# A change to a kernel

A Trainium2 kernel in Tile. Each change is traced through the code before it is run; then its result is given, and at the end why.

## The inputs

From the reference program:

~~~python
D_MODEL = 1024
BATCH = 1
SEQ = 128
DEPTH = 4
DEC_BATCH = 1
DEC_SEQ = 256
PAST_LEN = 128
GRID_W = 64
N_MIXERS = 3
N_LRU_LAYERS = (DEPTH + 2) // 3
N_SC_LAYERS = (DEPTH + 1) // 3
N_POOL_LAYERS = DEPTH // 3
D_RNN = D_MODEL
N_LRU_BLOCKS = 16
LRU_BLOCK = D_RNN // N_LRU_BLOCKS
LRU_CONV_W = 4
LRU_PAD_L = 2
LRU_PAD_R = 1
LRU_C = 8.0
SC_CONV_W = 3
POOL_WINDOWS = (2, 4, 8, 16)
N_POOL_GROUPS = 4
POOL_GROUP = D_MODEL // N_POOL_GROUPS
D_FF = 4 * D_MODEL
ALPHA = (2.0 * DEPTH) ** 0.25
BETA = (8.0 * DEPTH) ** -0.25
LN_EPS = 1e-5
kernel_name = 'hybrid_rglru_shortconv_pool_diffusion_step'
_drawn_inputs = setup_inputs
def setup_inputs(seed: int = 0) -> dict:
    key = jax.random.key(seed)
    ks = jax.random.split(key, 32)
    f32 = jnp.float32
    def nrm(k, shape, s):
        return jax.random.normal(k, shape, f32) * s
    u = jax.random.uniform(ks[20], (N_LRU_LAYERS, 2, D_RNN), f32, minval=0.9, maxval=0.999)
    sig = u ** (1.0 / LRU_C)
    lam = jnp.log(sig) - jnp.log1p(-sig)
    return {
        'x_prompt': nrm(ks[0], (BATCH, SEQ, D_MODEL), 1.0),
        'x_sample': nrm(ks[1], (DEC_BATCH, DEC_SEQ, D_MODEL), 1.0),
        'state_lru': nrm(ks[2], (DEC_BATCH, N_LRU_LAYERS, 2, D_RNN), 0.5),
        'c': nrm(ks[3], (DEC_BATCH, D_MODEL), 1.0),
        'c_ctx': nrm(ks[4], (D_MODEL,), 1.0),
        'w_mod': nrm(ks[5], (DEPTH, D_MODEL, 6 * D_MODEL), D_MODEL ** -0.5),
        'b_mod': nrm(ks[6], (DEPTH, 6 * D_MODEL), 0.02),
        'ln_g': 1.0 + nrm(ks[7], (DEPTH, 2, D_MODEL), 0.02),
        'ln_b': nrm(ks[8], (DEPTH, 2, D_MODEL), 0.02),
        'mlp_w1': nrm(ks[9], (DEPTH, D_MODEL, D_FF), D_MODEL ** -0.5),
        'mlp_b1': nrm(ks[10], (DEPTH, D_FF), 0.02),
        'mlp_w2': nrm(ks[11], (DEPTH, D_FF, D_MODEL), BETA * D_FF ** -0.5),
        'mlp_b2': nrm(ks[12], (DEPTH, D_MODEL), 0.02),
        'lru_w_in': nrm(ks[13], (N_LRU_LAYERS, D_MODEL, 2 * D_RNN), D_MODEL ** -0.5),
        'lru_conv_w': nrm(ks[14], (N_LRU_LAYERS, LRU_CONV_W, D_RNN), LRU_CONV_W ** -0.5),
        'lru_conv_b': nrm(ks[15], (N_LRU_LAYERS, D_RNN), 0.02),
        'lru_w_a': nrm(ks[16], (N_LRU_LAYERS, 2, N_LRU_BLOCKS, LRU_BLOCK, LRU_BLOCK), LRU_BLOCK ** -0.5),
        'lru_b_a': nrm(ks[17], (N_LRU_LAYERS, 2, D_RNN), 0.02),
        'lru_w_x': nrm(ks[18], (N_LRU_LAYERS, 2, N_LRU_BLOCKS, LRU_BLOCK, LRU_BLOCK), LRU_BLOCK ** -0.5),
        'lru_b_x': nrm(ks[19], (N_LRU_LAYERS, 2, D_RNN), 0.02),
        'lru_lambda': lam,
        'lru_w_out': nrm(ks[21], (N_LRU_LAYERS, D_RNN, D_MODEL), BETA * D_RNN ** -0.5),
        'sc_w_in': nrm(ks[22], (N_SC_LAYERS, D_MODEL, 3 * D_MODEL), D_MODEL ** -0.5),
        'sc_conv_w': nrm(ks[23], (N_SC_LAYERS, SC_CONV_W, D_MODEL), SC_CONV_W ** -0.5),
        'sc_w_out': nrm(ks[24], (N_SC_LAYERS, D_MODEL, D_MODEL), BETA * D_MODEL ** -0.5),
        'pool_w': nrm(ks[25], (N_POOL_LAYERS, N_POOL_GROUPS, POOL_GROUP, POOL_GROUP), BETA * POOL_GROUP ** -0.5),
        'pool_scale': 1.0 + nrm(ks[26], (N_POOL_LAYERS, D_MODEL), 0.1),
    }
def setup_inputs(seed=0):
    import zlib
    import numpy as np
    out = dict(_drawn_inputs(seed))
    spreads = {}
    factors = {'mlp_b1': 4.834, 'mlp_b2': 3.475, 'lru_b_a': 8.0, 'lru_b_x': 8.0, 'pool_scale': 3.84}
    for name, (base, spread) in spreads.items():
        noise = np.random.default_rng([zlib.crc32(name.encode()), seed]).standard_normal(out[name].shape)
        drawn = base * np.exp(spread * noise) if base else spread * noise
        out[name] = __import__('jax').numpy.asarray(drawn.astype(out[name].dtype))
    for name, factor in factors.items():
        out[name] = (out[name] * factor).astype(out[name].dtype)
    return out
~~~

## The kernel

This version passes the check below. Parts that the changes do not touch are left out, as marked.

~~~python
import heapq
import math
from contextlib import ExitStack
import numpy as np
import concourse.bass as bass
import concourse.tile as tile
from concourse import mybir
from concourse._compat import with_exitstack
F32 = mybir.dt.float32
F32R = mybir.dt.float32r
I32 = mybir.dt.int32
AF = mybir.ActivationFunctionType
ALU = mybir.AluOpType
P = 128
D = 1024
C = D // P
DEPTH = 4
TP = 128
TS = 256
T = TP + TS
DFF = 4 * D
ALPHA = (2.0 * DEPTH) ** 0.25
LN_EPS = 1e-5
GRID_W = 64
WINDOWS = (2, 4, 8, 16)
CONDS = ((0, TP), (TP, T))
LG = 388
LB = 392
LRU_SEG = ((0, TP, 0), (TP + 3, TP + 3 + TS, TP))
HG = 392
SCB = T + 3
PG = T + 8
PBUF = T + 24
BLK = 16
def ktouter(ms, kts):
    return [(k, m) for k in kts for m in ms]
def mouter(ms, kts):
    return [(k, m) for m in ms for k in kts]
K8 = list(range(8))
ORD_W1A = ktouter(range(4), K8) + mouter(range(4, 16), K8)
ORD_W1B = mouter(range(16, 32), K8)
ORD_W2 = [mouter(range(8), range(16 * h, 16 * h + 16)) for h in range(2)]
ORD_LIN = ktouter([8, 9, 0, 1], K8) + mouter([10, 11, 2, 3, 12, 13, 4, 5, 14, 15, 6, 7], K8)
_early, _late = range(6), (6, 7)
ORD_LOUT = (
    mouter(range(5), _early)
    + mouter([0], _late)
    + mouter([5], _early)
    + mouter([1, 2], _late)
    + mouter([6], _early)
    + mouter([3, 4, 5, 6], _late)
    + mouter([7], K8)
)
SC_M = [m for c in range(8) for m in (8 + c, 16 + c, c)]
ORD_SCIN = ktouter(SC_M[:4], K8) + mouter(SC_M[4:], K8)
ORD_OUT = mouter(range(8), K8)
ORD_POOL = [(2 * g + k, 2 * g + m) for g in range(4) for m in range(2) for k in range(2)]
SH1, SC1, G1, SH2, SC2, G2 = range(6)
ORD_MOD_PE = [
# ... lines 60 to 67 left out
ORD_MOD_DVE = [[(l, s) for s in (SH1, SC1, SC2)] for l in (1, 2, 3)]
MOD_PE = {v: i for i, v in enumerate(ORD_MOD_PE)}
MOD_DVE = {v: i for i, v in enumerate(sum(ORD_MOD_DVE, []))}
PCOLS = {}
# ... lines 72 to 94 left out
NPAR = _n
NEARLY = PCOLS["pos"][1]
NSCR = 12 * LB
RAW_BUFS = 4
W_BUFS = 4
@with_exitstack
def backbone_kernel(ctx, tc, xT, par, wmod0, wmodp, wmodv, w1, w2, lin, lgate, lout, scin, scout, poolw, y_out, st_out):
    nc = tc.nc
    act, vec, gp, pe = nc.scalar, nc.vector, nc.gpsimd, nc.tensor
    const = ctx.enter_context(tc.tile_pool(name="const", bufs=1))
    rawp = ctx.enter_context(tc.tile_pool(name="rawp", bufs=RAW_BUFS))
    wp = ctx.enter_context(tc.tile_pool(name="wp", bufs=W_BUFS))
    hidp = ctx.enter_context(tc.tile_pool(name="hidp", bufs=16))
    hp = ctx.enter_context(tc.tile_pool(name="hp", bufs=1))
    scr = ctx.enter_context(tc.tile_pool(name="scr", bufs=1))
    tmpp = ctx.enter_context(tc.tile_pool(name="tmpp", bufs=9))
    psp = ctx.enter_context(tc.tile_pool(name="psp", bufs=8, space=bass.MemoryType.PSUM))
    uid = [0]
    def nm(s):
        uid[0] += 1
        return f"{s}_{uid[0]}"
    def acc():
        return psp.tile([P, 512], F32, tag="acc", name=nm("acc"))
    def tmp(n=T):
        return tmpp.tile([P, LB], F32, tag="tmp", name=nm("tmp"))[:, :n]
    def cst(n, name, dt=F32):
        return const.tile([P, n], dt, tag=name, name=name)
    items = []
    def X(fn):
        items.append(("x", fn))
    def G(ap, fn):
        items.append(("g", ap, fn))
    def W(ap, tiles):
        raw = ["raw", ap, (len(tiles) + 7) // 8]
        for i in range(0, len(tiles), 8):
            items.append(("w", raw, i // 8, tiles[i : i + 8]))
    def SPLIT(*ks):
        items.append(("s", ks))
    tickno = [0]
    heap = []
    seq = [0]
    def defer(n, fn):
        seq[0] += 1
        heapq.heappush(heap, (tickno[0] + n, seq[0], fn))
    def tick():
        tickno[0] += 1
        while heap and heap[0][0] <= tickno[0]:
            heapq.heappop(heap)[2]()
    def flush():
        while heap:
            heapq.heappop(heap)[2]()
    def mm3(ps, hi, lo, xs, first, last, lazy=None):
        xhi, xlo = xs
        pe.matmul(ps, lhsT=hi, rhs=xhi, start=first, stop=False)
        pe.matmul(ps, lhsT=lo, rhs=xhi, start=False, stop=False)
        late = lambda: pe.matmul(ps, lhsT=hi, rhs=xlo, start=False, stop=last)
        if lazy is None:
            late()
        else:
            lazy.append(late)
    def linear(blocks, order, rhs, done, kt, wide=0, before=None):
        open_ = {}
        lazy, fin = [], []
        def make(i, k, m):
            def f(hi, lo):
                if before:
                    before(i)
                if m not in open_:
                    open_[m] = [acc(), 0]
                ps, cnt = open_[m]
                x = rhs(k, m)
                mm3(ps[:, : x[0].shape[-1]], hi, lo, x, cnt == 0, cnt == kt - 1, lazy if i < wide else None)
                open_[m][1] += 1
                if cnt == kt - 1:
                    del open_[m]
                    fin.append((m, ps))
                if i >= wide or i % 4 == 3:
                    for g in lazy:
                        g()
                    lazy.clear()
                    for a in fin:
                        done(*a)
                    fin.clear()
            return f
        for i in range(0, len(order), BLK):
            W(blocks[i // BLK], [make(i + t, k, m) for t, (k, m) in enumerate(order[i : i + BLK])])
    def split_hi_lo(src, hi, lo, on_lo=None):
        act.activation(hi, src, AF.Copy)
        (on_lo or vec).tensor_tensor(lo, src, hi.bitcast(F32), op=ALU.subtract)
    par_e = cst(NEARLY, "par_e")
    par_t = cst(NPAR, "par")
    def pv(name):
        a, b = PCOLS[name]
        return par_t[:, a:b]
    ones_s = cst(P, "ones_s")
    ones_m = cst(P, "ones_m")
    sil = const.tile([P, C, 32], F32, tag="sil", name="sil")
# ... lines 192 to 203 left out
    pick = cst(64, "pick")
    Xt = [cst(T, f"X{c}") for c in range(C)]
    modT = {}
    comb = {}
    def lnv(t, l, j):
        o = (l * 2 + j) * C * 2
        return t[:, o : o + C * 2]
    def col(t, c, k):
        i = 2 * c + k
        return t[:, i : i + 1]
    def lru_col(t, j, c, d):
        i = (j * C + c) * 2 + d
        return t[:, i : i + 1]
# ... lines 217 to 221 left out
        vec.tensor_scalar(sth, sth, 1.0, 0.5, op0=ALU.add, op1=ALU.mult)
# ... lines 223 to 244 left out
        vec.tensor_tensor(y, y, lam, op=ALU.max)
        vec.tensor_scalar(y, y, 85.0, -1.0, op0=ALU.min, op1=ALU.mult)
        vec.tensor_scalar(n, y, 1.4426950408889634, mag, op0=ALU.mult, op1=ALU.add)
# ... lines 248 to 253 left out
        vec.tensor_scalar(e.bitcast(I32), n.bitcast(I32), 23, None, op0=ALU.logical_shift_left)
        stt(e, q, 1.0, e, op0=ALU.add, op1=ALU.mult)
        vec.tensor_scalar(q, e, 2.0, None, op0=ALU.add)
        vec.reciprocal(q, q)
        vec.tensor_tensor(r, e, q, op=ALU.mult)
        vec.tensor_tensor(s2, r, r, op=ALU.mult)
# ... lines 260 to 266 left out
        vec.tensor_scalar(c8q, y, 2.0, None, op0=ALU.mult)
# ... lines 268 to 270 left out
    def gemv(l, v):
        src = wmodp[MOD_PE[l, v]]
        def chunk(k):
            def f(raw):
                if k == 0:
                    gps[0] = acc()
                for i in range(2):
                    for j in range(4):
                        pe.matmul(
                            gps[0][32 * j : 32 * j + 32, :256],
                            lhsT=sil[:, 2 * k + i, :],
                            rhs=raw[:, 1024 * i + 256 * j : 1024 * i + 256 * j + 256],
                            start=(k == 0 and i == 0),
                            stop=(k == 3 and i == 1),
                            tile_position=(0, 32 * j),
                        )
                if k == 3:
                    ps = gps[0]
                    def end():
                        collect(l, v, ps[:, :256], 0)
                        finish(l, v)
                    if in_tail[0]:
                        done_later.append(end)
                    else:
                        end()
            return f
        return [(src[k], chunk(k)) for k in range(4)]
    def collect(l, v, ps, c0):
        if (l, v) not in modT:
            modT[l, v] = const.tile([P, 2 * C], F32, tag=f"m{l % 2}{v}", name=f"m{l}{v}")
# ... lines 301 to 312 left out
    def finish(l, v):
        m = modT[l, v]
        n2 = 2 * C
        def ct(s):
            return const.tile([P, n2], F32, tag=f"{s}{l % 2}", name=f"{s}{l}")
# ... lines 318 to 344 left out
    def mac(vecs, first, step):
        t = scr.tile([P, NSCR], F32, tag="scr", name=nm("mac"))
        raw = [t[:, :2048], scr.tile([P, 6 * LB], F32, tag="xs", name=nm("macr"))]
        sums = [[t[:, 2048 + 1024 * i + 512 * k : 2560 + 1024 * i + 512 * k] for k in range(2)] for i in range(2)]
        blocks = [(v, h, b) for v in vecs for h in range(2) for b in range(2)]
        def fetch(i):
            if i < len(blocks):
                v, h, b = blocks[i]
                nc.sync.dma_start(raw[i % 2][:, :2048], wmodv[MOD_DVE[v], h, b])
        def one(i, q, k):
            a = sums[i // 2 % 2][k]
            x = raw[i % 2][:, 512 * q : 512 * q + 512]
            c = 4 * (i % 2) + q
            w = sil[:, c, k : k + 1]
            if c == 0:
                vec.tensor_scalar(a, x, w, None, op0=ALU.mult)
            else:
                vec.scalar_tensor_tensor(a, x, w, a, op0=ALU.mult, op1=ALU.add)
        def close(i):
            (l, v), h, _ = blocks[i]
            ps = acc()
            for k in range(2):
# ... lines 367 to 379 left out
        fetch(1)
        at = lambda n: first + int(n * step)
        for i in range(len(blocks)):
            for q in range(4):
                for k in range(2):
                    defer(at(8 * i + 2 * q + k), lambda a=(i, q, k): one(*a))
            defer(at(8 * i + 8) + 2, lambda i=i: fetch(i + 2))
            if i % 2 == 1:
                defer(at(8 * i + 8) + 10, lambda i=i: close(i))
    first_mod = const.tile([P, 32], F32, tag="m00", name="m00")
    first_ps = [None]
    def gemv_first(h):
        def chunk(k):
            def f(raw):
                if k == 0:
                    first_ps[0] = acc()
                for i in range(2):
                    for j in range(4):
                        pe.matmul(
                            first_ps[0][32 * j : 32 * j + 32, :256],
                            lhsT=sil[:, 2 * k + i, :],
                            rhs=raw[:, 1024 * i + 256 * j : 1024 * i + 256 * j + 256],
                            start=(k == 0 and i == 0),
                            stop=(k == 3 and i == 1),
                            tile_position=(0, 32 * j),
                        )
                if k == 3:
                    t = tmp(256)
                    vec.transpose(t, first_ps[0][:, :256])
                    sel = lambda x: x.rearrange("p (s c k) -> p s c k", s=2, k=2)[:, :, 4 * h : 4 * h + 4, :]
                    o = PCOLS["bmod0"][0]
                    vec.tensor_tensor(
                        sel(first_mod),
                        t.rearrange("p (s c k) -> p s c k", s=2, k=32)[:, :, :, 0:2],
                        sel(par_e[:, o : o + 32]),
                        op=ALU.add,
                    )
                    one = first_mod[:, 16 + 8 * h : 24 + 8 * h]
                    vec.tensor_scalar(one, one, 1.0, None, op0=ALU.add)
            return f
        return [(wmod0[h, k], chunk(k)) for k in range(4)]
    gq = [q for v in ORD_MOD_PE for q in gemv(*v)]
    gpos = [0]
    def GV(n):
        for _ in range(n):
            if gpos[0] < len(gq):
                G(*gq[gpos[0]])
                gpos[0] += 1
    def parking(back):
        fetch, use = park()
        items.insert(len(items) - back, ("x", fetch))
        return use
    def spread(start, n):
        n = min(n, len(gq) - gpos[0])
        body = items[start:]
        del items[start:]
        at = [(i + 1) * len(body) // (n + 1) for i in range(n)]
        for i, it in enumerate(body):
            while at and at[0] <= i:
                at.pop(0)
                GV(1)
            items.append(it)
        GV(len(at))
    hcur = {"first": []}
    def resid(c, ps, g, segs=((0, TP, 0), (TP, T, TP))):
        for k, (a, b, o) in enumerate(segs):
            n = b - a
            vec.scalar_tensor_tensor(
                Xt[c][:, o : o + n], ps[:, a:b], col(g, c, k), Xt[c][:, o : o + n], op0=ALU.mult, op1=ALU.add
            )
    def ln_evac(idx, segs=((0, TP, 0), (TP, T, TP)), fast=False, late=False):
        sq = {}
        held = []
        s2eng = vec if fast else gp
        def done(c, ps):
            resid(c, ps, comb["g", idx], segs)
            if c == 0:
                defer(1 if late else 3, shift)
            elif 0 in sq:
                stat(c)
            else:
                held.append(c)
        def shift():
            pss = acc()
            pe.matmul(pss[:, :T], lhsT=ones_s, rhs=Xt[0], start=True, stop=True)
            act.activation(ssb, pss[:, :T], AF.Copy)
            for i in range(2 if late else C):
                (vec if fast and i > 2 else gp).tensor_tensor(Xt[i], Xt[i], ssb, op=ALU.subtract)
            if late:
                hcur["late"] = True
                hcur["m"] = acc(), acc()
            sq[0] = True
            stat(0)
            for i in held:
                stat(i)
            held.clear()
        def stat(c):
            sq[c] = tmp()
            act.activation(sq[c], Xt[c], AF.Square)
            if late:
                for m, x in zip(hcur["m"], (Xt[c], sq[c])):
                    pe.matmul(m[:, :T], lhsT=ones_m, rhs=x, start=(c == 0), stop=(c == C - 1))
            elif c == 1:
                gp.tensor_tensor(s1t, Xt[0], Xt[1], op=ALU.add)
                s2eng.tensor_tensor(s2t, sq[0], sq[1], op=ALU.add)
            elif 1 < c < 7:
                gp.tensor_tensor(s1t, s1t, Xt[c], op=ALU.add)
                s2eng.tensor_tensor(s2t, s2t, sq[c], op=ALU.add)
            elif c == 7:
                hcur["sq7"] = sq[7]
            if c == 4:
                act.activation(warm, Xt[4][:, 0:1], AF.Abs_reciprocal_sqrt)
        return done
    def ln_tail(idx, dst, parked=None, ng=3, lazy=False):
        def stats_a():
            in_tail[0] = True
            if hcur.pop("late", None):
                return
            m1, m2 = acc(), acc()
            hcur["m"] = (m1, m2)
            pe.matmul(m1[:, :T], lhsT=ones_m, rhs=s1t, start=True, stop=False)
            pe.matmul(m2[:, :T], lhsT=ones_m, rhs=s2t, start=True, stop=False)
            pe.matmul(m1[:, :T], lhsT=ones_m, rhs=Xt[7], start=False, stop=True)
            pe.matmul(m2[:, :T], lhsT=ones_m, rhs=hcur["sq7"], start=False, stop=True)
        X(stats_a)
        if parked:
            X(parked)
        GV(ng)
        def tail():
            m1, m2 = (t[:, :T] for t in hcur["m"])
            msq, v, y0, w, r = tmp(), tmp(), tmp(), tmp(), tmp()
            def cen(c):
                vec.tensor_tensor(Xt[c], Xt[c], m1, op=ALU.subtract)
            act.activation(msq, m1, AF.Square)
            vec.scalar_tensor_tensor(v, m2, LN_EPS, msq, op0=ALU.add, op1=ALU.subtract)
            act.activation(y0, v, AF.Abs_reciprocal_sqrt)
            cen(0)
            vec.tensor_tensor(w, v, y0, op=ALU.mult)
            vec.scalar_tensor_tensor(w, w, -0.5, y0, op0=ALU.mult, op1=ALU.mult)
            done_r = vec.scalar_tensor_tensor(r, w, 1.5, y0, op0=ALU.add, op1=ALU.mult)
            hold = [None]
            def chunk(c):
                vec.tensor_tensor(Xt[c], Xt[c], r, op=ALU.mult)
                nxt = dst(c)
                if c + 2 < C:
                    cen(c + 2)
                if hold[0]:
                    hold[0]()
                hold[0] = nxt
                if c == C - 1 or (lazy and c % 2 == 1):
                    nxt()
                    hold[0] = None
            hcur["chunk"] = chunk
            hcur["first"] = []
            with tc.issue_after(done_r.ins):
                cen(1)
                if not lazy:
                    chunk(0)
                    with ExitStack() as es:
                        for ins in hcur["first"]:
                            es.enter_context(tc.issue_after(ins.ins))
                        chunk(1)
                    for c in range(2, C):
                        chunk(c)
                for f in done_later:
                    f()
                done_later.clear()
                in_tail[0] = False
        X(tail)
    def mod_h(c, src, gg, bb, out, offs=((0, TP), (TP, T)), on_vec=False):
        for k, (a, b) in enumerate(CONDS):
            o = offs[k][0]
            if on_vec:
                last = vec.tensor_scalar(
                    out[:, o : o + b - a], src[:, a:b], col(gg, c, k), col(bb, c, k), op0=ALU.mult, op1=ALU.add
                )
                hcur["first"] = [last]
            else:
                act.activation(
                    out[:, o : o + b - a], src[:, a:b], AF.Identity, bias=col(bb, c, k), scale=col(gg, c, k)
                )
    def h_pair(c, n):
        if c == 0:
            hcur["t"] = hp.tile([P, C * 2 * LB], F32R, tag="h", name=nm("h"))
        t = hcur["t"][:, c * 2 * LB : (c + 1) * 2 * LB]
        hcur[c] = (t[:, :n], t[:, LB : LB + n])
        return hcur[c]
    def new_h(c, h, n=T, lo_eng=None):
        hi, lo = h_pair(c, n)
        ins = act.activation(hi, h, AF.Copy)
        if c == 0:
            hcur["first"].append(ins)
        return lambda: (lo_eng or vec).tensor_tensor(lo, h, hi.bitcast(F32), op=ALU.subtract)
    def park(n=3):
        todo = gq[gpos[0] : gpos[0] + n]
        gpos[0] += len(todo)
        def fetch():
            if not todo:
                return
            t = hp.tile([P, C * 2 * LB], F32, tag="h", name=nm("park"))
            for i, q in enumerate(todo):
                v = t[:, i * BLK * P : (i + 1) * BLK * P]
                nc.sync.dma_start(v, q[0])
                parked.append((q[1], v))
        def use():
            for f, v in parked:
                f(v)
            parked.clear()
        parked = []
        return fetch, use
    def pad(t):
        for a, b in ((0, 2), (2 + TP, 5 + TP), (5 + T, HG)):
            gp.memset(t[:, a:b], 0.0)
        return (2, 0), (5 + TP, 0)
    def to_h(idx, kind):
        def dst(c):
            gg, bb = comb["h", idx]
            if kind == "pool":
                mod_h(c, Xt[c], gg, bb, pool_buf[c], offs=((8, 0), (16 + TP, 0)))
                fin = pool_stage(c)
            else:
                h = tmp(HG if kind == "lru" else T)
                mod_h(c, Xt[c], gg, bb, h, offs=pad(h) if kind == "lru" else CONDS, on_vec=(c == 0))
                fin = new_h(c, h, h.shape[-1])
            l, j = divmod(idx - 1, 2)
            g = lnv(ag, l, j)
            if j == 0:
                def update():
                    xb = comb["xb", idx]
                    for k, (a, b) in enumerate(CONDS):
                        gp.tensor_scalar(
                            Xt[c][:, a:b], Xt[c][:, a:b], col(g, c, k), col(xb, c, k), op0=ALU.mult, op1=ALU.add
                        )
                defer(16 + 6 * c, update)
            else:
                xb = lnv(ab, l, j)
                gp.tensor_scalar(Xt[c], Xt[c], col(g, c, 0), col(xb, c, 0), op0=ALU.mult, op1=ALU.add)
            if hcur.get("late"):
                gp.tensor_tensor(Xt[c], Xt[c], ssb, op=ALU.subtract)
            return fin
        return dst
    def final_y(c):
        g, b = lnv(pv("lng"), DEPTH - 1, 1), lnv(pv("lnb"), DEPTH - 1, 1)
        ins = act.activation(Xt[c], Xt[c], AF.Identity, bias=col(b, c, 0), scale=col(g, c, 0))
        if c == 0:
            hcur["first"] = [ins]
        nc.sync.dma_start(y_out[c], Xt[c])
        return lambda: None
    hrhs = lambda k, m: hcur[k]
    hid = {}
    def hslot(m, n=T):
        t = hidp.tile([P, 2 * LB], F32R, tag="hid", name=nm("hid"))
        hid[m] = (t[:, :n], t[:, n : 2 * n])
        return hid[m]
    def hraw():
        return hidp.tile([P, 2 * LB], F32, tag="hid", name=nm("hidf"))
    hidrhs = lambda k, m: hid[k % 16]
    def mlp(l, todo=()):
        if todo:
            X(lambda: mac(todo, 32, 4.4))
        def up(m, ps):
            i = PCOLS["b1"][0] + l * 32 + m
            r, q = tmp(), tmp()
            hi, lo = hslot(m % 16)
            act.activation(r, ps[:, :T], AF.Relu, bias=par_t[:, i : i + 1])
            act.activation(hi, r, AF.Square)
            vec.tensor_tensor(q, r, r, op=ALU.mult)
            vec.tensor_tensor(lo, q, hi.bitcast(F32), op=ALU.subtract)
        def down0(m, ps):
            resid(m, ps, comb["g", 2 * l + 1])
        linear([w1[l, i] for i in range(8)], ORD_W1A, hrhs, up, 8, wide=32)
        linear([w2[l, i] for i in range(8)], ORD_W2[0], hidrhs, down0, 16)
        linear([w1[l, 8 + i] for i in range(8)], ORD_W1B, hrhs, up, 8)
        linear([w2[l, 8 + i] for i in range(8)], ORD_W2[1], hidrhs, ln_evac(2 * l + 1), 16)
        return parking(12)
    def lru(l, j, ng):
        S = {}
        ring = [0]
        def alloc():
            S["y"] = [hslot(c, LG) for c in range(C)]
            t = scr.tile([P, NSCR], F32, tag="scr", name=nm("lru"))
            xs = scr.tile([P, 6 * LB], F32R, tag="xs", name=nm("xs"))
            at = [0]
            def take(n):
                at[0] += n
                return t[:, at[0] - n : at[0]]
            S["xst"] = [xs[:, 2 * LB * i : 2 * LB * (i + 1)] for i in range(3)]
            S["xct"] = [take(LB) for _ in range(4)]
            S["ring"] = [hraw() for _ in range(8)] + [take(2 * LB) for _ in range(2)]
            S["ggt"] = [take(LB) for _ in range(4)]
        def buf():
            ring[0] += 1
            return S["ring"][ring[0] % len(S["ring"])][:, : 2 * LG]
        def rec_done(c, ps):
            xc = S["xct"][c % 4][:, :LG]
# ... lines 675 to 677 left out
            def conv():
                vec.tensor_scalar(
                    xc, ps[:, 0:LG], par_t[:, w : w + 1], par_t[:, cb : cb + 1], op0=ALU.mult, op1=ALU.add
                )
                for k in range(1, 4):
                    vec.scalar_tensor_tensor(
                        xc, ps[:, k : k + LG], par_t[:, w + k : w + k + 1], xc, op0=ALU.mult, op1=ALU.add
                    )
            t = S["xst"][c % 3]
            S["xs", c] = (t[:, :LG], t[:, LG : 2 * LG])
            d = 4 if c == 1 else 0
            defer(1 + d, conv)
            defer(4 + d, lambda: act.activation(t[:, :LG], xc, AF.Copy))
            defer(
                4 + d,
                lambda: vec.tensor_tensor(t[:, LG : 2 * LG], xc, t[:, :LG].bitcast(F32), op=ALU.subtract),
            )
        def gates(g):
            def make(i):
                c, d, k = 2 * g + i // 4, (i // 2) % 2, i % 2
                def f(hi, lo):
                    if i % 4 == 0:
                        S["tr", c], S["ti", c] = buf(), buf()
                    ps = acc()[:, :LG]
                    mm3(ps, hi, lo, S["xs", c], True, True)
                    dst = S[("tr", "ti")[k], c][:, d * LG : (d + 1) * LG]
                    act.activation(dst, ps, AF.Tanh, scale=0.5, bias=lru_col((bah, bxh)[k], j, c, d))
                    if i == 7:
                        chain(g)
                return f
            W(lgate[j, g], [make(i) for i in range(8)])
# ... lines 709 to 712 left out
            def s_p(c):
                ti = S["ti", c]
                vec.scalar_tensor_tensor(
                    two(ti),
                    two(ti),
                    1.0,
                    S["xc", c].unsqueeze(1).to_broadcast([P, 2, LG]),
                    op0=ALU.add,
                    op1=ALU.mult,
                )
            def s_tau(c):
                S["tau", c] = buf()
                for d in range(2):
                    s = slice(d * LG, (d + 1) * LG)
                    cq = lru_col(c8q, j, c, d)
                    act.activation(S["tau", c][:, s], S["tr", c][:, s], AF.Tanh, scale=cq, bias=cq)
            def s_sqrt(c):
                act.activation(S["tau", c], S["tau", c], AF.Sqrt, scale=0.25)
                gp.tensor_tensor(S["ti", c], S["ti", c], S["tau", c], op=ALU.mult)
            def s_a(c):
                S["a", c] = buf()
                for d in range(2):
                    s = slice(d * LG, (d + 1) * LG)
                    ch = lru_col(c8h, j, c, d)
                    act.activation(S["a", c][:, s], S["tr", c][:, s], AF.Exp, scale=ch, bias=ch)
            def s_u(c):
                a, u = S["a", c], S["ti", c]
                vec.scalar_tensor_tensor(u, a, 1.0, u, op0=ALU.add, op1=ALU.mult)
                e = PCOLS["edge"][0] + (j * C + c) * 6
                gp.memset(gap(a), 0.0)
                gp.tensor_copy(gap(u), two(par_t[:, e : e + 6]))
            def s_scan(c):
                a, u, h = S["a", c], S["ti", c], S["tr", c]
                n = LG - 1
                vec.tensor_tensor_scan(h[:, :n], a[:, :n], u[:, :n], 0.0, op0=ALU.mult, op1=ALU.add)
                hb = PCOLS["h0b"][0] + j * C + c
                rev = lambda t: t[:, LG : LG + n][:, ::-1]
                vec.tensor_tensor_scan(rev(h), rev(a), rev(u), par_t[:, hb : hb + 1], op0=ALU.mult, op1=ALU.add)
            def s_sum(c):
                h = S["tr", c]
                hs = tmp(LG)
                gp.memset(hs[:, LG - 1 :], 0.0)
                gp.tensor_tensor(hs[:, : LG - 1], h[:, : LG - 1], h[:, LG : 2 * LG - 1], op=ALU.add)
                i = j * 16 + c
                gp.tensor_copy(st[:, i : i + 1], h[:, TP - 1 : TP])
                gp.tensor_copy(st[:, i + 8 : i + 9], h[:, LG : LG + 1])
                S["hs", c] = hs
            def s_y(c):
                gg = S["gg", c]
                vec.scalar_tensor_tensor(gg, gg, 0.5, S["hs", c], op0=ALU.mult, op1=ALU.mult)
                hi, lo = S["y"][c]
                split_hi_lo(gg, hi, lo)
# ... lines 765 to 776 left out
        def gate_done(c, ps):
            ps = ps[:, :LG]
            q, t = tmp(LG), tmp(LG)
            gg = S["ggt"][c % 4][:, :LG]
            S["gg", c] = gg
            k0 = 0.7978845608028654
            act.activation(q, ps, AF.Square, scale=math.sqrt(k0 * 0.044715))
            def poly():
                vec.scalar_tensor_tensor(q, q, k0, ps, op0=ALU.add, op1=ALU.mult)
            defer(1, poly)
            defer(3, lambda: act.activation(t, q, AF.Tanh))
            defer(4, lambda: vec.scalar_tensor_tensor(gg, t, 1.0, ps, op0=ALU.add, op1=ALU.mult))
        def in_done(m, ps):
            (rec_done if m >= 8 else gate_done)(m % 8, ps)
        def cut(n):
            out = part[: n]
            del part[:n]
            items.extend(out)
        def lrhs(k, m):
            hi, lo = hcur[k]
            return (hi, lo) if m >= 8 else (hi[:, 2 : 2 + LG], lo[:, 2 : 2 + LG])
        X(alloc)
        start = len(items)
        linear([lin[j, i] for i in range(8)], ORD_LIN, lrhs, in_done, 8, wide=32)
        part = items[start:]
        del items[start:]
        cut(5)
        gates(0)
        cut(3)
        gates(1)
        cut(4)
        gates(2)
        cut(3)
        gates(3)
        cut(1)
        spread(start + 4, ng)
        linear([lout[j, i] for i in range(4)], ORD_LOUT, lambda k, m: S["y"][k], ln_evac(2 * l, segs=LRU_SEG, fast=True), 8)
        return parking(6)
    def short_conv(l, ng=0):
        start = len(items)
        S = {}
        def alloc():
            S["y"] = [hslot(c) for c in range(C)]
            S["buf"] = [hraw() for _ in range(2)]
            S["cv"] = [hraw() for _ in range(2)]
            for t in S["buf"]:
                gp.memset(t[:, 0:1], 0.0)
                gp.memset(t[:, 129:130], 0.0)
                gp.memset(t[:, 386:387], 0.0)
        X(alloc)
        def done(m, ps):
            kind, c = divmod(m, 8)
            ps = ps[:, :T]
            buf, cv = S["buf"][c % 2], S["cv"][c % 2]
            if kind == 1:
                t = tmp()
                S["c", c] = t
                act.activation(t, ps, AF.Copy)
            elif kind == 2:
                t = S["c", c]
                for a, b, o in ((0, TP, 1), (TP, T, 2)):
                    vec.tensor_tensor(buf[:, a + o : b + o], t[:, a:b], ps[:, a:b], op=ALU.mult)
                w = PCOLS["scw"][0] + c * 3
                n = T + 1
                vec.tensor_scalar(cv[:, :n], buf[:, 0:n], par_t[:, w : w + 1], None, op0=ALU.mult)
                for k in range(1, 3):
                    vec.scalar_tensor_tensor(
                        cv[:, :n], buf[:, k : k + n], par_t[:, w + k : w + k + 1], cv[:, :n], op0=ALU.mult, op1=ALU.add
                    )
            else:
                t = tmp()
                for a, b, o in ((0, TP, 0), (TP, T, 1)):
                    vec.tensor_tensor(t[:, a:b], cv[:, a + o : b + o], ps[:, a:b], op=ALU.mult)
                hi, lo = S["y"][c]
                split_hi_lo(t, hi, lo)
        linear([scin[i] for i in range(12)], ORD_SCIN, hrhs, done, 8, wide=32)
        linear([scout[i] for i in range(4)], ORD_OUT, lambda k, m: S["y"][k], ln_evac(2 * l), 8)
        spread(start, ng)
        return parking(6)
    pool_buf = {}
# ... lines 857 to 870 left out
    def pool_stage(c):
# ... lines 872 to 878 left out
        elif win == 4:
            n = PBUF - 1
            vec.tensor_tensor(cs[:, 1 : 1 + n], b[:, :n], b[:, 1 : 1 + n], op=ALU.add)
            vec.tensor_tensor(s[:, :PG], cs[:, 1 + o : 1 + o + PG], cs[:, 3 + o : 3 + o + PG], op=ALU.add)
        else:
            vec.tensor_tensor_scan(
                cs[:, 1 : 1 + PBUF], pool_t["one"][:, :PBUF], b, 0.0, op0=ALU.mult, op1=ALU.add
            )
            vec.tensor_tensor(s[:, :PG], cs[:, o + win : o + win + PG], cs[:, o : o + PG], op=ALU.subtract)
# ... lines 888 to 895 left out
        return new_h(c, s[:, :PG], PG, lo_eng=gp)
    def pool_mix(l, ng):
        start = len(items)
        linear(
            [poolw],
            ORD_POOL,
            hrhs,
            ln_evac(2 * l, segs=((0, TP, 0), (TP + 8, PG, TP)), fast=True, late=True),
            2,
            before=lambda i: [hcur["chunk"](2 * (i // 4) + q) for q in range(2)] if i % 4 == 0 else None,
        )
        spread(start, ng)
    def first(h):
        p0 = PCOLS["pos"][0]
        view = lambda c: Xt[c][:, TP:].rearrange("p (r w) -> p r w", w=GRID_W)
        shp = [P, TS // GRID_W, GRID_W]
        fin = None
        for c in range(4 * h, 4 * h + 4):
            if h == 0:
                e = par_e[:, p0 + 4 * c : p0 + 4 * c + 4].unsqueeze(2)
            else:
                o = p0 + 16 + GRID_W * (c - 4)
                e = par_e[:, o : o + GRID_W].unsqueeze(1)
            vec.tensor_tensor(view(c), view(c), e.to_broadcast(shp), op=ALU.add)
        for c in range(4 * h, 4 * h + 4):
            t = tmp(HG)
            mod_h(c, Xt[c], first_mod[:, 16:], first_mod[:, :16], t, offs=pad(t), on_vec=(c % 4 == 0))
            f = new_h(c, t, HG)
            if fin:
                fin()
            fin = f
            gp.tensor_scalar(Xt[c], Xt[c], ALPHA, None, op0=ALU.mult)
        fin()
    def loads(*cs):
        for c in cs:
            nc.sync.dma_start(Xt[c], xT[c])
    g0, g1 = gemv_first(0), gemv_first(1)
    X(setup_params)
    G(*g0[0])
    X(lambda: loads(*range(4)))
    for q in g0[1:]:
        G(*q)
    X(lambda: first(0))
    SPLIT(0, 1)
    X(lambda: loads(*range(4, 8)))
    head = len(items)
    for q in g1:
        G(*q)
    X(lambda: first(1))
    SPLIT(2, 3, 4)
    X(lambda: nc.sync.dma_start(par_t, par))
    X(setup_late)
    tail0 = len(items)
    use = lru(0, 0, 12)
    move = [it for it in items[tail0:] if it[0] != "x"][:2]
    for it in move:
        items.remove(it)
    items[head + 2 : head + 2] = move[1:]
    items[head:head] = move[:1]
    ln_tail(1, to_h(1, "mm"), use)
    use = mlp(0, ORD_MOD_DVE[0])
    ln_tail(2, to_h(2, "mm"), use)
    use = short_conv(1)
    ln_tail(3, to_h(3, "mm"), use)
    use = mlp(1, ORD_MOD_DVE[1])
    X(pool_alloc)
    ln_tail(4, to_h(4, "pool"), use, lazy=True)
    pool_mix(2, 3)
    ln_tail(5, to_h(5, "mm"), ng=5)
    use = mlp(2, ORD_MOD_DVE[2])
    ln_tail(6, to_h(6, "lru"), use, ng=1)
    use = lru(3, 1, 0)
    ln_tail(7, to_h(7, "mm"), use, ng=1)
    use = mlp(3)
    ln_tail(8, final_y, use)
    X(lambda: nc.sync.dma_start(st_out, st))
    LEAD = W_BUFS - 1
    halves = [it for it in items if it[0] == "w"]
    index = {id(it): k for k, it in enumerate(halves)}
    auto = 2
    order = []
    def want(k):
        if k < len(halves) and halves[k][2] == 0:
            order.append(halves[k][1])
    for it in items:
        if it[0] == "g":
            order.append(it)
        elif it[0] == "s":
            for k in it[1]:
                want(k)
        elif it[0] == "w" and index[id(it)] >= auto:
            want(index[id(it)] + LEAD)
    raws = {}
    dptr = [0]
    def issue():
        if dptr[0] < len(order):
            it = order[dptr[0]]
            dptr[0] += 1
            t = rawp.tile([P, BLK * P], F32, tag="raw", name=nm("raw"))
            ap = it[1]
            nc.sync.dma_start(t[:, : ap.shape[-1]], ap)
            raws[id(it)] = t
    wt = {}
    split_done = set()
    def split_a(k):
        _, raw, i, _ = halves[k]
        hi = wp.tile([P, 1024], F32R, tag="whi", name=nm("whi"))
        lo = wp.tile([P, 1024], F32R, tag="wlo", name=nm("wlo"))
        wt[k] = (hi, lo)
        act.activation(hi, raws[id(raw)][:, i * 1024 : (i + 1) * 1024], AF.Copy)
    def split_b(k):
        _, raw, i, _ = halves[k]
        hi, lo = wt[k]
        vec.tensor_tensor(lo, raws[id(raw)][:, i * 1024 : (i + 1) * 1024], hi.bitcast(F32), op=ALU.subtract)
        split_done.add(k)
        if i + 1 == raw[2]:
            del raws[id(raw)]
            issue()
    started = False
    for it in items:
        if it[0] == "x":
            it[1]()
            if not started:
                for _ in range(RAW_BUFS):
                    issue()
# ... lines 1021 to 1041 left out
    flush()
def _pack(w, order):
    k, m = w.shape
    t = w.reshape(k // P, P, m // P, P)
    kk = np.array([o[0] for o in order])
    mm = np.array([o[1] for o in order])
    a = t[kk, :, mm, :].reshape(len(order) // BLK, BLK, P, P)
    return np.ascontiguousarray(a.transpose(0, 2, 1, 3).reshape(len(order) // BLK, P, BLK * P))
def _fm(a):
    a = np.asarray(a)
    return np.moveaxis(a.reshape(a.shape[:-1] + (a.shape[-1] // P, P)), -1, 0)
def _dup(a):
    return np.repeat(a[..., None], 2, axis=-1)
def _flat(a):
    return np.ascontiguousarray(a).reshape(P, -1)
def _pos_embed():
    nf = D // 4
    freq = np.exp(np.float32(-math.log(10000.0)) * np.arange(nf, dtype=np.float32) / np.float32(nf))
    out = []
    for n in (TS // GRID_W, GRID_W):
        ang = np.arange(n).astype(np.float32)[:, None] * freq
        e = np.concatenate([np.sin(ang), np.cos(ang)], axis=-1).astype(np.float32)
        out.append(_fm(e).transpose(0, 2, 1).reshape(P, -1))
    return np.concatenate(out, axis=1)
def _pool_edges():
    out = np.ones((4, 2, 8), np.float32)
    for g, w in enumerate(WINDOWS):
        t = np.arange(TP)
        cnt = np.clip(t + w - w // 2, 0, TP) - np.clip(t - w // 2, 0, TP)
        f = np.float32(w) / cnt.astype(np.float32)
        out[g, 0], out[g, 1] = f[:8], f[-8:]
    return np.ascontiguousarray(np.broadcast_to(out.reshape(1, -1), (P, 64)))
def _layout(i):
    a = {k: np.asarray(v) for k, v in i.items()}
    f = np.float32
    r = {}
    x = np.concatenate([a["x_prompt"][0], a["x_sample"][0]], axis=0)
    r["xT"] = np.ascontiguousarray(x.T).reshape(C, P, T)
    par = np.zeros((P, NPAR), f)
    def put(name, v):
        s, e = PCOLS[name]
        par[:, s:e] = _flat(v)
# ... lines 1084 to 1101 left out
    put("scw", _fm(a["sc_conv_w"][0]).transpose(0, 2, 1))
    put("psc", _dup(_fm(a["pool_scale"][0])))
    put("pedge", _pool_edges())
    r["par"] = par
    wm = a["w_mod"].reshape(DEPTH, C, P, 6, C, 4, 32)
    wp = [wm[l, :, :, s].reshape(4, 2, P, C, 4, 32).transpose(0, 2, 1, 4, 3, 5) for l, s in ORD_MOD_PE]
    r["wmodp"] = np.stack(wp).reshape(len(wp), 4, P, 2048)
    wv = [wm[l, :, :, s].reshape(2, 4, P, 2, 4, 4, 32).transpose(3, 0, 2, 1, 5, 4, 6) for l, s in sum(ORD_MOD_DVE, [])]
    r["wmodv"] = np.stack(wv).reshape(len(wv), 2, 2, P, 2048)
    w0 = wm[0, :, :, :2].reshape(4, 2, P, 2, 2, 4, 4, 32).transpose(4, 0, 2, 1, 6, 3, 5, 7)
    r["wmod0"] = np.ascontiguousarray(w0).reshape(2, 4, P, 2048)
    r["w1"] = np.stack([_pack(w, ORD_W1A + ORD_W1B) for w in a["mlp_w1"]])
    r["w2"] = np.stack([_pack(w, ORD_W2[0] + ORD_W2[1]) for w in a["mlp_w2"]])
    r["lin"] = np.stack([_pack(w, ORD_LIN) for w in a["lru_w_in"]])
    lg = np.zeros((2, 4, P, 2, 2, 2, P), f)
    for q, name in enumerate(("lru_w_a", "lru_w_x")):
        w = a[name].reshape(2, 2, 4, 2, 2, 64, 64)
        for b in range(2):
            lg[:, :, b * 64 : b * 64 + 64, :, :, q, b * 64 : b * 64 + 64] = w[:, :, :, :, b].transpose(0, 2, 4, 3, 1, 5)
    r["lgate"] = lg.reshape(2, 4, P, 1024)
    r["lout"] = np.stack([_pack(w, ORD_LOUT) for w in a["lru_w_out"]])
    r["scin"] = _pack(a["sc_w_in"][0], ORD_SCIN)
# ... lines 1124 to 1129 left out
_INS = ["xT", "par", "wmod0", "wmodp", "wmodv", "w1", "w2", "lin", "lgate", "lout", "scin", "scout", "poolw"]
def _build(arrays):
    import concourse.bacc as _bacc
    nc = _bacc.Bacc("TRN2", target_bir_lowering=False, num_devices=1, dynamic_dma_scratch_size=1024)
    args = [
        nc.dram_tensor(f"in_{n}", arrays[f"in_{n}"].shape, F32, kind="ExternalInput").ap() for n in _INS
    ]
    args.append(nc.dram_tensor("out_y", (C, P, T), F32, kind="ExternalOutput").ap())
    args.append(nc.dram_tensor("out_st", (P, 32), F32, kind="ExternalOutput").ap())
    with tile.TileContext(nc) as tc:
        backbone_kernel(tc, *args)
    return nc
def kernel(**inputs):
    from concourse.bass_utils import run_bass_kernel_spmd as _run
    lay = _layout(inputs)
    arrays = {f"in_{n}": np.ascontiguousarray(lay[n]) for n in _INS}
    nc = _build(arrays)
    r = _run(nc, [arrays], core_ids=[0])
    y = np.asarray(r.results[0]["out_y"]).reshape(D, T).T
    s = np.asarray(r.results[0]["out_st"]).reshape(P, 2, 2, C).transpose(1, 2, 3, 0).reshape(1, 2, 2, D)
    return (
        np.ascontiguousarray(y[:TP])[None],
        np.ascontiguousarray(y[TP:])[None],
        np.ascontiguousarray(s),
    )
~~~

## The check

Each version is built for the chip and then run in the instruction-level simulator with its race detector on. The run must end, and the outputs must be finite and agree with the reference within bounds. A version can fail by a data race, a semaphore race, a deadlock, NaN or inf, wrong values, a read of memory that it has not written, or a refusal by the build. The simulator fills memory that was never written with NaN and refuses most reads of bytes that still belong to an earlier tile. Tile gives a tile its slot at its first write; tiles of one tag take their slots in the order in which the code first writes them, while other ready work may be reordered; a deadlock over slots is found when the kernel is built.

## Change 1, to the kernel above

~~~diff
--- before.py
+++ after.py
@@ -40,7 +40,7 @@
 ORD_W1A = ktouter(range(4), K8) + mouter(range(4, 16), K8)
 ORD_W1B = mouter(range(16, 32), K8)
 ORD_W2 = [mouter(range(8), range(16 * h, 16 * h + 16)) for h in range(2)]
-ORD_LIN = ktouter([8, 9, 0, 1], K8) + mouter([10, 11, 2, 3, 12, 13, 4, 5, 14, 15, 6, 7], K8)
+ORD_LIN = ktouter([8, 9, 10, 0, 1, 2], K8) + mouter([3, 11, 12, 13, 4, 5, 14, 15, 6, 7], K8)
 _early, _late = range(6), (6, 7)
 ORD_LOUT = (
     mouter(range(5), _early)
@@ -152,7 +152,7 @@
             late()
         else:
             lazy.append(late)
-    def linear(blocks, order, rhs, done, kt, wide=0, before=None):
+    def linear(blocks, order, rhs, done, kt, wide=0, grp=4, before=None):
         open_ = {}
         lazy, fin = [], []
         def make(i, k, m):
@@ -168,7 +168,7 @@
                 if cnt == kt - 1:
                     del open_[m]
                     fin.append((m, ps))
-                if i >= wide or i % 4 == 3:
+                if i >= wide or i % grp == grp - 1:
                     for g in lazy:
                         g()
                     lazy.clear()
@@ -393,20 +393,21 @@
             def f(raw):
                 if k == 0:
                     first_ps[0] = acc()
-                for i in range(2):
+                for i in range(4):
                     for j in range(4):
+                        o = 512 * i + P * j
                         pe.matmul(
-                            first_ps[0][32 * j : 32 * j + 32, :256],
-                            lhsT=sil[:, 2 * k + i, :],
-                            rhs=raw[:, 1024 * i + 256 * j : 1024 * i + 256 * j + 256],
+                            first_ps[0][32 * j : 32 * j + 32, :P],
+                            lhsT=sil[:, 4 * k + i, :],
+                            rhs=raw[:, o : o + P],
                             start=(k == 0 and i == 0),
-                            stop=(k == 3 and i == 1),
+                            stop=(k == 1 and i == 3),
                             tile_position=(0, 32 * j),
                         )
-                if k == 3:
-                    t = tmp(256)
-                    vec.transpose(t, first_ps[0][:, :256])
-                    sel = lambda x: x.rearrange("p (s c k) -> p s c k", s=2, k=2)[:, :, 4 * h : 4 * h + 4, :]
+                if k == 1:
+                    t = tmp(P)
+                    vec.transpose(t, first_ps[0][:, :P])
+                    sel = lambda x: x.rearrange("p (s c k) -> p s c k", s=2, k=2)[:, :, 2 * h : 2 * h + 2, :]
                     o = PCOLS["bmod0"][0]
                     vec.tensor_tensor(
                         sel(first_mod),
@@ -414,10 +415,10 @@
                         sel(par_e[:, o : o + 32]),
                         op=ALU.add,
                     )
-                    one = first_mod[:, 16 + 8 * h : 24 + 8 * h]
+                    one = first_mod[:, 16 + 4 * h : 20 + 4 * h]
                     vec.tensor_scalar(one, one, 1.0, None, op0=ALU.add)
             return f
-        return [(wmod0[h, k], chunk(k)) for k in range(4)]
+        return [(wmod0[h, k], chunk(k)) for k in range(2)]
     gq = [q for v in ORD_MOD_PE for q in gemv(*v)]
     gpos = [0]
     def GV(n):
@@ -685,7 +686,7 @@
                     )
             t = S["xst"][c % 3]
             S["xs", c] = (t[:, :LG], t[:, LG : 2 * LG])
-            d = 4 if c == 1 else 0
+            d = (0, 4, 8)[c] if c < 3 else 0
             defer(1 + d, conv)
             defer(4 + d, lambda: act.activation(t[:, :LG], xc, AF.Copy))
             defer(
@@ -797,19 +798,19 @@
             return (hi, lo) if m >= 8 else (hi[:, 2 : 2 + LG], lo[:, 2 : 2 + LG])
         X(alloc)
         start = len(items)
-        linear([lin[j, i] for i in range(8)], ORD_LIN, lrhs, in_done, 8, wide=32)
+        linear([lin[j, i] for i in range(8)], ORD_LIN, lrhs, in_done, 8, wide=48, grp=6)
         part = items[start:]
         del items[start:]
-        cut(5)
+        cut(7)
         gates(0)
+        cut(2)
+        gates(1)
         cut(3)
-        gates(1)
-        cut(4)
         gates(2)
         cut(3)
         gates(3)
         cut(1)
-        spread(start + 4, ng)
+        spread(start + 6, ng)
         linear([lout[j, i] for i in range(4)], ORD_LOUT, lambda k, m: S["y"][k], ln_evac(2 * l, segs=LRU_SEG, fast=True), 8)
         return parking(6)
     def short_conv(l, ng=0):
@@ -910,16 +911,16 @@
         view = lambda c: Xt[c][:, TP:].rearrange("p (r w) -> p r w", w=GRID_W)
         shp = [P, TS // GRID_W, GRID_W]
         fin = None
-        for c in range(4 * h, 4 * h + 4):
-            if h == 0:
+        for c in (2 * h, 2 * h + 1):
+            if h < 2:
                 e = par_e[:, p0 + 4 * c : p0 + 4 * c + 4].unsqueeze(2)
             else:
                 o = p0 + 16 + GRID_W * (c - 4)
                 e = par_e[:, o : o + GRID_W].unsqueeze(1)
             vec.tensor_tensor(view(c), view(c), e.to_broadcast(shp), op=ALU.add)
-        for c in range(4 * h, 4 * h + 4):
+        for c in (2 * h, 2 * h + 1):
             t = tmp(HG)
-            mod_h(c, Xt[c], first_mod[:, 16:], first_mod[:, :16], t, offs=pad(t), on_vec=(c % 4 == 0))
+            mod_h(c, Xt[c], first_mod[:, 16:], first_mod[:, :16], t, offs=pad(t), on_vec=(c % 2 == 0))
             f = new_h(c, t, HG)
             if fin:
                 fin()
@@ -929,29 +930,36 @@
     def loads(*cs):
         for c in cs:
             nc.sync.dma_start(Xt[c], xT[c])
-    g0, g1 = gemv_first(0), gemv_first(1)
     X(setup_params)
-    G(*g0[0])
-    X(lambda: loads(*range(4)))
-    for q in g0[1:]:
-        G(*q)
+    use = lru(0, 0, 12)
+    body = items[1:]
+    del items[1:]
+    items.append(body.pop(0))
+    early = [it for it in body if it[0] == "w"][:6]
+    def start(h):
+        q = gemv_first(h)
+        G(*q[0])
+        X(lambda: loads(2 * h, 2 * h + 1))
+        G(*q[1])
+    start(0)
     X(lambda: first(0))
     SPLIT(0, 1)
-    X(lambda: loads(*range(4, 8)))
-    head = len(items)
-    for q in g1:
-        G(*q)
+    start(1)
+    items.append(early[0])
     X(lambda: first(1))
-    SPLIT(2, 3, 4)
+    SPLIT(2, 3)
+    items.append(early[1])
+    start(2)
+    items.append(early[2])
+    X(lambda: first(2))
+    SPLIT(4, 5)
+    items.append(early[3])
+    start(3)
     X(lambda: nc.sync.dma_start(par_t, par))
     X(setup_late)
-    tail0 = len(items)
-    use = lru(0, 0, 12)
-    move = [it for it in items[tail0:] if it[0] != "x"][:2]
-    for it in move:
-        items.remove(it)
-    items[head + 2 : head + 2] = move[1:]
-    items[head:head] = move[:1]
+    X(lambda: first(3))
+    items.extend(early[4:])
+    items.extend(it for it in body if it not in early)
     ln_tail(1, to_h(1, "mm"), use)
     use = mlp(0, ORD_MOD_DVE[0])
     ln_tail(2, to_h(2, "mm"), use)
@@ -972,7 +980,7 @@
     LEAD = W_BUFS - 1
     halves = [it for it in items if it[0] == "w"]
     index = {id(it): k for k, it in enumerate(halves)}
-    auto = 2
+    auto = 3
     order = []
     def want(k):
         if k < len(halves) and halves[k][2] == 0:
@@ -1108,8 +1116,8 @@
     r["wmodp"] = np.stack(wp).reshape(len(wp), 4, P, 2048)
     wv = [wm[l, :, :, s].reshape(2, 4, P, 2, 4, 4, 32).transpose(3, 0, 2, 1, 5, 4, 6) for l, s in sum(ORD_MOD_DVE, [])]
     r["wmodv"] = np.stack(wv).reshape(len(wv), 2, 2, P, 2048)
-    w0 = wm[0, :, :, :2].reshape(4, 2, P, 2, 2, 4, 4, 32).transpose(4, 0, 2, 1, 6, 3, 5, 7)
-    r["wmod0"] = np.ascontiguousarray(w0).reshape(2, 4, P, 2048)
+    w0 = wm[0, :, :, :2].reshape(2, 4, P, 2, 4, 2, 4, 32).transpose(4, 0, 2, 1, 6, 3, 5, 7)
+    r["wmod0"] = np.ascontiguousarray(w0).reshape(4, 2, P, 2048)
     r["w1"] = np.stack([_pack(w, ORD_W1A + ORD_W1B) for w in a["mlp_w1"]])
     r["w2"] = np.stack([_pack(w, ORD_W2[0] + ORD_W2[1]) for w in a["mlp_w2"]])
     r["lin"] = np.stack([_pack(w, ORD_LIN) for w in a["lru_w_in"]])
~~~

### Trace

**Step 1. The diff, hunk by hunk.**
- `ORD_LIN`: six outputs go k-outer (48 tiles), then ten m-outer. It touches `lin` packing and the open `acc` banks.
- `linear`: gains `grp`, and the lazy flush becomes `i % grp == grp - 1`.
- `gemv_first`: four input chunks per raw tile, 128 output columns, two raw tiles per h, h from 0 to 3.
- `rec_done`: delay `d` is 0, 4, 8 for c = 0, 1, 2.
- `lru`: `wide=48, grp=6`, cuts 7/2/3/3/1, spread from `start + 6`.
- `first`: two channels per call.
- Start sequence: `lru` is traced early and its items rearranged, with four `start(h)` calls and `setup_late` before `first(3)`.
- `auto = 3`.
- `_layout`: `wmod0` becomes (4, 2, P, 2048).

**Step 2. Is `ORD_LIN` complete?** 6·8 + 10·8 = 128 tiles, 8 blocks, 16 halves. The m values are 8, 9, 10, 0, 1, 2, 3, 11, 12, 13, 4, 5, 14, 15, 6, 7, each once. The cuts sum to 7+2+3+3+1 = 16. `_pack` uses the same list.

**Step 3. Does the new `wmod0` match its reader?** The reshape gives axes k(2), i(4), P, s(2), h(4), c(2), j(4), 32, and the transpose gives h, k, p, i, j, s, c, 32. Strides inside a row are i 512, j 128, s 64, c 32. The reader takes `o = 512 * i + P * j` with `sil[:, 4 * k + i, :]`, which agrees. Start is at k=0, i=0 for each j; the four j outputs lie in four quadrants, and the Trainium skill's PSUM page says a first matmul clears only the bank × quadrants it writes. Stop is at k=1, i=3. After the transpose, s=2, k=32 leaves c=2, matching `2 * h : 2 * h + 2`. The scale columns for h=3 are 28:32, which is 16+2·6 to 16+2·8. The values land correctly.

**Step 4. Are h chunks written before the early halves read them?** Tile i reads k = i // 6.
- Half 0, i 0..7: k 0, 1, after `first(0)`.
- Half 1, i 8..15: k 1, 2, after `first(1)`.
- Half 2, i 16..23: k 2, 3, same.
- Half 3, i 24..31: k 4, 5, after `first(2)`.
- Half 4 starts at k 5, after `first(3)`.

Each `first` ends with `fin()`, so lo exists too. The position branch `h < 2` covers c 0..3, and `c - 4` starts at 0 for h=2. All reads have a writer.

**Step 5. Does grp=6 break weight tiles of 8?** Tiles 6 and 7 keep `late` until i=11, inside half 1. Tiles 30 and 31 read half 3's `whi` at i=35, inside half 4, where the automatic split of half 7 may take the same one of four slots. Could that be a cycle? The late matmul needs only half 3's hi and h chunk 5. No matmul before i=35 reads half 7. The split waits on PE, and PE does not wait on the split. Tiles 36..39 flush at 41 in half 5, likewise with the split of half 8. Tile 47 satisfies 47 % 6 = 5, so nothing is left at the end of the wide part. The dependency is acyclic.

**Step 6. Raw and split order.** The order list starts g00, g01, b0, g10, g11, b1, g20, g21, b2, b3, g30, g31, gate0. Four are issued first, then one per consumption. At `SPLIT(0, 1)`, b0 is present; at `SPLIT(2, 3)`, b1 was issued after g01; at `SPLIT(4, 5)`, b2 was issued after g11. Half 3 with LEAD 3 wants half 6, b3, issued after b1 ended. Gate0, half index 7, is issued once b2 ends. Indices 0..5 come from SPLIT and 6 onward from auto=3, so no half is missed. The exact loop in lines 1021 to 1041 is left out.

**Step 7. Item list surgery.** At `body = items[1:]`, items[0] is `setup_params` and body[0] is alloc. `it not in early` can compare two w tuples, hence two different APs. Printed code does not show AP equality; ordinary equality or identity gives False for different slices. Within one raw, i differs. Alloc now precedes `setup_late`, but its tiles are first written by conv or the gates, after i=47, and a slot comes at the first write. `par_t` is loaded before `setup_late` and before any conv.

**Step 8. PSUM count.** Six open accumulators plus one `first_ps` is seven of eight. In the second `lru`, m1, m2, one gemv and six make nine. Does that lock? `v` reads m2 early, and `cen(7)` reads m1; neither depends on the lin matmuls. The sixth accumulator only waits. After i=47, the convs are at +1, +5, +9 and the polynomial tail at +4, so banks are freed during half 6 and `gates(0)`.

**Step 9. Rings in lru.**
- `xst` (3): c=3 overwrites c=0 after half 7, past `gates(0)`. c=4 overwrites c=1 after half 8, also past it. c=5 overwrites c=2 after half 9, past `gates(1)`. Channels 0 and 1 are ready at +4 and +8 for `gates(0)`, eight tiles later. Channel 2 at +12 falls before `gates(1)`.
- `xct` (4): c=4's conv comes 17 ticks after `gates(0)`, where it was 41. `s_p(0)` must precede it.
- `ggt` (4): c=4's gg comes at 44 ticks, where it was 60.
- `ring` (10): 4 from `gates(0)`, 4 from its chain, then tr2, ti2. tr3 takes tr0's buffer at about 20 ticks, where it was 28.

**Step 10. Are those distances enough?** The chain's defer values are left out. `ORD_LOUT` reads y of c=6, 7 after 30 tiles, with one lin half before, so in the passing code a chain emits `s_y` within about 38 ticks. That closes `ggt` at 44. `s_p` depends only on ti and xc and is listed first, so 17 ticks is plausible. `s_sum(0)` before tick 20 is neither shown nor refuted. If late, tr0 would be overwritten by program order, giving finite wrong values. For `gates(2)` the distance is 28 ticks, and for `gates(3)` 28, the old minimum.

**Step 11. tmp tag.** Three gate outputs finish together and take q, t three times, six of nine. Each q is freed at its tanh, so the tag does not lock.

**Step 12. Weighing.** No printed line leads to a failure. The riskiest new access is tr3 in `S["ring"]`, about eight ticks nearer to chain(0), and no printed line fully closes it. For the lazy reads across halves, the independence of `late` from later splits closes the question. The forecast is a pass, with wrong values from the ring as the main alternative.

Verdict before the run: it passes the check (chance of passing: 66 in 100).

### Result

The version passed the check.

## Why change 1 passed

A near version read memory that it had not written, or went out of bounds:

~~~text
RuntimeError: Attempt to read data for sbuf tensor xs_14_133 (id: 46) accessed memory that's uninitialized
~~~

From that version to this one:

~~~diff
--- before.py
+++ after.py
@@ -41,5 +41,5 @@
 ORD_W1B = mouter(range(16, 32), K8)
 ORD_W2 = [mouter(range(8), range(16 * h, 16 * h + 16)) for h in range(2)]
-ORD_LIN = ktouter([8, 9, 10, 0, 1, 2], K8) + mouter([11, 3, 12, 13, 4, 5, 14, 15, 6, 7], K8)
+ORD_LIN = ktouter([8, 9, 10, 0, 1, 2], K8) + mouter([3, 11, 12, 13, 4, 5, 14, 15, 6, 7], K8)
 _early, _late = range(6), (6, 7)
 ORD_LOUT = (
@@ -802,9 +802,9 @@
         part = items[start:]
         del items[start:]
-        cut(6)
+        cut(7)
         gates(0)
         cut(2)
         gates(1)
-        cut(4)
+        cut(3)
         gates(2)
         cut(3)
~~~

The easiest place to break is the hand-over from `rec_done` to `gates(0)`. With `grp=6`, outputs 8, 9 and 10 (channels 0, 1 and 2) all reach `rec_done` at i=47. The write to `S["xs", 0]` is deferred by 4 ticks and that to `S["xs", 1]` by 8. `cut(7)` puts one lin half, tiles 48 to 55, between i=47 and `gates(0)`. Gate tile 0 then comes nine tiles after i=47 and channel 1's first gate tile thirteen.

In the near version `cut(6)` ended at tile 47, so `gates(0)` read `S["xs", 0]` while its copy was still in the heap. The message names only `xs_14_133`; the reader is likely that first gate matmul. The tick's exact place in the loop is left out, but one tile cannot supply four ticks.

`mouter([3, 11, ...` makes the inserted half a gate output. Had 11 stayed there, its copy would fall due four ticks later, among channel 0's tiles of `gates(0)`, and land in `S["xst"][0]`, which channel 0's gates read (not run). Now m=11 ends at tile 63, and half 8, the second of `cut(2)`, gives its copy time before `gates(1)`.

The deciding rule comes from the code and the check: an operand's write must be emitted before its reader, since a deferred write is not in the program until its tick.

On a chip. No chip run of this version is shown, and a pass in the simulator leaves that open.

The trace in hindsight. The forecast was right. Step 9 decided it: channels 0 and 1 "ready at +4 and +8 for `gates(0)`, eight tiles later", and channel 2 at +12 before `gates(1)`. It did not state channel 3's readiness, which holds: m=11 ends at tile 63 and `gates(1)` follows tile 71. The distances 17 against 41, 44 against 60, and 20 against 28 recount correctly. Step 10 rested on the left-out defer values of `chain`, and step 6 partly on the left-out main loop. The run settles the ring doubt for values in the simulator: tr3 does not overtake the last use of tr0. It also settles the nine-bank question of step 8, since the build found no deadlock.

To carry over. When accumulation groups are widened so that several outputs finish on one tile, recount the ticks from that tile to the first consumer against every deferred write, and check which output fills the gap, because it may reuse the slot being read.
